# A change to a kernel

A Trainium2 kernel in raw Bass. Each change is traced through the code before it is run; then its result is given, and at the end why.

## The inputs

From the reference program:

~~~python
D_MODEL = 1024
BATCH = 1
SEQ = 256
DEPTH = 2
N_MIXERS = 2
N_CONV_LAYERS = (DEPTH + 1) // 2
N_ATTN_LAYERS = DEPTH // 2
D_FF = 2816
CONV_WIDTH = 3
HEAD_DIM = 64
N_Q_HEADS = D_MODEL // HEAD_DIM
N_KV_HEADS = 4
GROUP = N_Q_HEADS // N_KV_HEADS
WINDOW = 128
BLOCK = 128
ROPE_THETA = 10000.0
RMS_EPS = 1e-6
kernel_name = "hybrid_shortconv_swa_sink_macaron"
_drawn_inputs = setup_inputs
def setup_inputs(seed: int = 0) -> dict:
    key = jax.random.key(seed)
    ks = jax.random.split(key, 20)
    D, F = D_MODEL, D_FF
    qkv_w = (N_Q_HEADS + 2 * N_KV_HEADS) * HEAD_DIM
    def nrm(k, shape, fan_in):
        return jax.random.normal(k, shape, jnp.float32) * (fan_in ** -0.5)
    def gain(k, shape):
        return 1.0 + 0.05 * jax.random.normal(k, shape, jnp.float32)
    x = jax.random.normal(ks[0], (BATCH, SEQ, D), jnp.float32)
    positions = jnp.broadcast_to(jnp.arange(SEQ, dtype=jnp.int32)[None, :], (BATCH, SEQ))
    return {
        "x": x,
        "positions": positions,
        "ln_ff1": gain(ks[1], (DEPTH, D)),
        "w_ff1_in": nrm(ks[2], (DEPTH, D, 2 * F), D),
        "w_ff1_out": nrm(ks[3], (DEPTH, F, D), F),
        "ln_mix": gain(ks[4], (DEPTH, D)),
        "ln_ff2": gain(ks[5], (DEPTH, D)),
        "w_ff2_in": nrm(ks[6], (DEPTH, D, 2 * F), D),
        "w_ff2_out": nrm(ks[7], (DEPTH, F, D), F),
        "conv_w_in": nrm(ks[8], (N_CONV_LAYERS, D, 3 * D), D),
        "conv_kernel": nrm(ks[9], (N_CONV_LAYERS, CONV_WIDTH, D), CONV_WIDTH),
        "conv_w_out": nrm(ks[10], (N_CONV_LAYERS, D, D), D),
        "attn_w_qkv": nrm(ks[11], (N_ATTN_LAYERS, D, qkv_w), D),
        "attn_sinks": 0.5 * jax.random.normal(ks[12], (N_ATTN_LAYERS, N_Q_HEADS), jnp.float32),
        "attn_w_o": nrm(ks[13], (N_ATTN_LAYERS, N_Q_HEADS * HEAD_DIM, D), N_Q_HEADS * HEAD_DIM),
        "ln_final": gain(ks[14], (D,)),
    }
def setup_inputs(seed=0):
    import zlib
    import numpy as np
    out = dict(_drawn_inputs(seed))
    spreads = {}
    factors = {'attn_sinks': 8.0}
    for name, (base, spread) in spreads.items():
        noise = np.random.default_rng([zlib.crc32(name.encode()), seed]).standard_normal(out[name].shape)
        drawn = base * np.exp(spread * noise) if base else spread * noise
        out[name] = __import__('jax').numpy.asarray(drawn.astype(out[name].dtype))
    for name, factor in factors.items():
        out[name] = (out[name] * factor).astype(out[name].dtype)
    return out
~~~

## The kernel

This version passes the check below. Parts that the changes do not touch are left out, as marked.

~~~python
from contextlib import ExitStack
import math
import numpy as np
import concourse.bass as bass
from concourse import mybir
F32 = mybir.dt.float32
F32R = mybir.dt.float32r
I32 = mybir.dt.int32
ALU = mybir.AluOpType
ACT = mybir.ActivationFunctionType
AX = mybir.AxisListType
P = 128
D = 1024
SEQ = 256
NT = SEQ // P
KD = D // P
F = 2816
UNIT = 256
NJ = F // UNIT
W = 512
HALF = KD // 2
HD = 64
NKV = 4
NQ = 16
EPS = 1e-6
THETA = 10000.0
NEG = -3.4028234663852886e38
FF, CONV, ATTN = "ff", "conv", "attn"
STAGES = [FF, CONV, FF, FF, ATTN, FF]
IN_UNITS = {FF: NJ, CONV: 3 * D // W, ATTN: (NQ + 2 * NKV) * HD // W}
OUT_UNITS = {FF: NJ, CONV: D // UNIT, ATTN: D // UNIT}
IN_BASE = [sum(IN_UNITS[k] for k in STAGES[:s]) for s in range(len(STAGES) + 1)]
OUT_BASE = [sum(OUT_UNITS[k] for k in STAGES[:s]) for s in range(len(STAGES) + 1)]
FF_INDEX = {0: 0, 2: 1, 3: 2, 5: 3}
WARM_UP = 18
PIECES = 4
LOOP_FROM, LOOP_TURNS = 2, 4
Q = 32
CONV_COLS = [D, 2 * D, D + W, 2 * D + W, 0, W]
ATTN_COLS = [NQ * HD, 0, W]
GAIN_ROWS = len(STAGES) * KD
CONV_ROWS = 3 * KD
def two_pi_parts(count, bits):
    parts, rest = [], 2 * math.pi
    for _ in range(count - 1):
        _, e = math.frexp(rest)
# ... lines 47 to 51 left out
def attention_group(g):
    chunk, r = divmod(g, 6)
    if r < 2:
        return 0, list(range(8 * chunk + r, 8 * chunk + 8, 2))
    first = 8 * chunk + (0, 1, 4, 5)[r - 2]
    return 1, [first, first + 2]
GROUPS = 12
BATCH_LAST = [1, 5, 7, 11]
def exps_through(g):
    return sum(len(attention_group(n)[1]) for n in range(g + 1))
def late_out_at(n, kt):
    return 4 * (n - 2) + 2 * kt
def rope_writes(n):
    return 4 * n if n <= 2 else 8 + 2 * (n - 2)
def build(nc, x_in, positions, ln_ff1, w_ff1_in, w_ff1_out, ln_mix, ln_ff2, w_ff2_in, w_ff2_out,
# ... lines 67 to 70 left out
    gains = [ln_ff1, ln_mix, ln_ff2]
    with ExitStack() as ctx:
        def sb(name, shape, dt=F32):
            return ctx.enter_context(nc.sbuf_tensor(name, shape, dt))
        def sem(name):
            return ctx.enter_context(nc.semaphore(name))
        raw_in = sb("raw_in", [P, KD, W])
        raw_out = sb("raw_out", [P, 2, D])
        in_hi = sb("in_hi", [P, 2, KD, W], F32R)
        in_lo = sb("in_lo", [P, 2, KD, W], F32R)
# ... lines 81 to 83 left out
        xT_hi = sb("xT_hi", [P, KD, SEQ], F32R)
        xT_lo = sb("xT_lo", [P, KD, SEQ], F32R)
# ... lines 86 to 91 left out
        scratch = sb("scratch", [P, 6656])
        ident = sb("ident", [P, P])
        band = sb("band", [P, 2 * P])
        rows = sb("rows", [GAIN_ROWS + CONV_ROWS, P])
        cols = sb("cols", [P, GAIN_ROWS + CONV_ROWS])
# ... lines 97 to 108 left out
        minus_half = sb("minus_half", [P, 1])
        warm = sb("warm", [P, 1])
# ... lines 111 to 123 left out
        PAD = SEQ + 2
        z_feat = scratch[:, 2048:2048 + KD * PAD].rearrange("p (k n) -> p k n", k=KD)
# ... lines 126 to 132 left out
        kT = scratch[:, 4608:5632].rearrange("p (h n) -> p h n", h=NKV)
        pT = scratch[:, 5632:6656].rearrange("p (s n) -> p s n", s=2)
        hT_f = scratch[:, 6144:6656].rearrange("p (k n) -> p k n", k=2)
        g_fin = scratch[:, 0:D]
        fin = scratch[:, D:3 * D].rearrange("p (t n) -> p t n", t=NT)
        acc = [[ctx.enter_context(nc.psum_tensor(f"acc{t}{h}", [P, W], F32)) for h in range(2)] for t in range(NT)]
        proj = [ctx.enter_context(nc.psum_tensor(f"proj{t}", [P, W], F32)) for t in range(NT)]
        tp = [ctx.enter_context(nc.psum_tensor(f"tp{i}", [P, W], F32)) for i in range(2)]
        tp4 = [b[:, :].rearrange("p (k n) -> p k n", k=HALF) for b in tp]
        scores = [acc[0], proj]
        pT_ps = [acc[1][0], tp[0]]
        o_ps = [acc[1][1], tp[1]]
        oT_ps = [0, 1, 0, 0]
        x_landed = [sem(f"x_landed{t}") for t in range(NT)]
        rows_landed = sem("rows_landed")
        pos_landed = sem("pos_landed")
        g_fin_landed = sem("g_fin_landed")
        in_landed = [sem(f"in_landed{q}") for q in range(PIECES)]
        out_landed = [sem(f"out_landed{h}") for h in range(2)]
# ... lines 152 to 155 left out
        proj_done = sem("proj_done")
# ... lines 157 to 160 left out
        xT_ps = sem("xT_ps")
        gained = sem("gained")
        xT_hi_done = sem("xT_hi_done")
        xT_lo_done = sem("xT_lo_done")
# ... lines 165 to 174 left out
        consts_ready = sem("consts_ready")
        cols_ps = sem("cols_ps")
        cols_ready = sem("cols_ready")
# ... lines 178 to 180 left out
        pads_ready = sem("pads_ready")
# ... lines 182 to 210 left out
        stored = sem("stored")
        def gain_of(m, half):
            layer, which = divmod(m, 3)
            at = (2 * which + layer) * KD + half * HALF
            return cols[:, at:at + HALF].unsqueeze(2).to_broadcast([P, HALF, P])
        block = ctx.enter_context(nc.Block())
        @block.sync
        def _(sp):
            def load_in(u, s, col, up=None, pieces=range(PIECES)):
                src = w_in[s].rearrange("(k p) n -> p k n", p=P)
                for q in pieces:
                    if not isinstance(u, int) or u >= 1:
                        sp.wait_ge(in_lo_done, PIECES * (u - 1) + q + 1)
                    ks = slice(2 * q, 2 * q + 2)
                    if up is None:
                        sp.dma_start(raw_in[:, ks, :], src[:, ks, bass.ds(col, W)]).then_inc(in_landed[q], 32)
                    else:
                        for n, at in enumerate((col, up)):
                            sp.dma_start(raw_in[:, ks, n * UNIT:(n + 1) * UNIT],
                                         src[:, ks, bass.ds(at, UNIT)]).then_inc(in_landed[q], 16)
            def load_out(o, s, row):
                for h in range(2):
                    if not isinstance(o, int) or o >= 1:
                        sp.wait_ge(out_lo_done, 2 * (o - 1) + h + 1)
                    sp.dma_start(raw_out[:, h, :], w_out[s][bass.ds(row + h * P, P), :]).then_inc(out_landed[h], 16)
            def first_in(s):
                if s == len(STAGES):
                    return
                col = {FF: 0, CONV: CONV_COLS[0], ATTN: ATTN_COLS[0]}[STAGES[s]]
                load_in(IN_BASE[s], s, col, F if STAGES[s] == FF else None)
            sp.dma_start(x[:, 0, :], x_in[0, 0:P, :]).then_inc(x_landed[0], 16)
            load_in(0, 0, 0, F, (0, 1))
            sp.dma_start(x[:, 1, :], x_in[0, P:2 * P, :]).then_inc(x_landed[1], 16)
            load_in(0, 0, 0, F, (2, 3))
            load_in(1, 0, UNIT, F + UNIT)
            sp.dma_start(sink[:, :], attn_sinks[0].partition_broadcast(P)).then_inc(pos_landed, 16)
            sp.dma_start(freq[:, :], inv_freq).then_inc(pos_landed, 16)
            with nc.allow_non_contiguous_dma(reason="256 positions, four bytes each"):
                sp.dma_start(pos_i[:, :], positions[0].rearrange("(t p) -> p t", p=P)).then_inc(pos_landed, 16)
            for s, kind in enumerate(STAGES):
                u, o = IN_BASE[s], OUT_BASE[s]
                if kind == FF:
                    if s > 0:
                        load_in(u + 1, s, UNIT, F + UNIT)
                    load_out(o, s, 0)
                    with sp.Fori(1, NJ - 1) as j:
                        load_in(u + 1 + j, s, (j + 1) * UNIT, (j + 1) * UNIT + F)
                        load_out(o + j, s, j * UNIT)
                    first_in(s + 1)
# ... lines 260 to 287 left out
        def _(pool):
            pool.memset(ident[:, :], 0.0).then_inc(ident_ready, 1)
            pool.wait_ge(ident_ready, 1)
            pool.affine_select(out=ident[:, :], in_=ident[:, :], compare_op=ALU.not_equal, fill=1.0, base=0,
                               pattern=[[-1, P]], channel_multiplier=1).then_inc(ident_ready, 1)
            pool.memset(minus_half[:, :], -0.5).then_inc(consts_ready, 1)
            pool.memset(band[:, :], 0.0).then_inc(consts_ready, 1)
            pool.wait_ge(consts_ready, 2)
            pool.affine_select(out=band[:, :], in_=band[:, :], compare_op=ALU.is_ge, fill=NEG, base=-1,
                               pattern=[[1, 2 * P]], channel_multiplier=-1).then_inc(consts_ready, 1)
            pool.wait_ge(consts_ready, 3)
            pool.affine_select(out=band[:, :], in_=band[:, :], compare_op=ALU.is_ge, fill=NEG, base=P,
                               pattern=[[-1, 2 * P]], channel_multiplier=1).then_inc(consts_ready, 1)
            pool.memset(z_feat[:, :, 0:2], 0.0).then_inc(pads_ready, 1)
            def rope_sums(n):
                heads = NKV if n < 2 else 8
                a = rope_cos[:, 0:heads * HD].rearrange("p (h e d) -> p h e d", h=heads, e=2)
                b = rope_sin[:, 0:heads * HD].rearrange("p (h e d) -> p h e d", h=heads, e=2)
                pool.wait_ge(rope_ab, n + 1)
                if n >= 4:
                    pool.wait_ge(qk_ps, n - 1)
                if n < 2:
                    dst = kd_tok[:, n, :].rearrange("p (h c e d) -> p c h e d", h=heads, c=2, e=2)
                    dsts = [dst[:, 0], dst[:, 1]]
                else:
                    dsts = [q_tok[:, n % 2, :].rearrange("p (h e d) -> p h e d", h=heads, e=2)]
                for to in dsts:
                    pool.tensor_tensor(to[:, :, 0, :], a[:, :, 0, :], b[:, :, 1, :], ALU.subtract).then_inc(rope_out, 1)
                    pool.tensor_tensor(to[:, :, 1, :], a[:, :, 1, :], b[:, :, 0, :], ALU.add).then_inc(rope_out, 1)
            for m in range(len(STAGES) + 1):
                for t in range(NT):
                    i = 2 * m + t
                    pool.wait_ge(sq_ready, i + 1)
                    pool.tensor_scalar(mean_sq[:, i:i + 1], sq_sum[:, i:i + 1], 1.0 / D, EPS,
                                       ALU.mult, ALU.add).then_inc(mean_ready, 1)
                    pool.wait_ge(mean_ready, i + 1)
                    pool.tensor_tensor(rstd[:, i:i + 1], mean_sq[:, i:i + 1], minus_half[:, :],
                                       ALU.pow).then_inc(rstd_ready, 1)
                if m < len(STAGES) and STAGES[m] == ATTN:
                    for n in range(6):
                        rope_sums(n)
        @block.scalar
        def _(act):
            def split_in(u, slot, pieces):
                for q in pieces:
                    act.wait_ge(in_landed[q], 32 * (u + 1))
                    if q == 0 and (not isinstance(u, int) or u >= 2):
                        act.wait_ge(proj_done, 2 * (u - 1))
                    act.activation(in_hi[:, slot, 2 * q:2 * q + 2, :], raw_in[:, 2 * q:2 * q + 2, :],
                                   ACT.Copy).then_inc(in_hi_done, 1)
            def split_out(o, slot, halves=(0, 1)):
                for h in halves:
                    act.wait_ge(out_landed[h], 16 * (o + 1))
                    if h == 0 and (not isinstance(o, int) or o >= 2):
                        act.wait_ge(out_used, o - 1)
                    act.activation(out_hi[:, slot, h, :], raw_out[:, h, :], ACT.Copy).then_inc(out_hi_done, 1)
            def split_late_out(s, n, halves=(0, 1)):
                slot = (IN_BASE[s + 1] - 1) % 2
                for h in halves:
                    act.wait_ge(out_landed[h], 16 * (OUT_BASE[s] + n + 1))
                    if h == 0:
                        act.wait_ge(proj_done, 2 * IN_BASE[s + 1])
                    k = late_out_at(n, h)
                    act.activation(in_hi[:, slot, k:k + 2, :],
                                   raw_out[:, h, :].rearrange("p (k n) -> p k n", k=2), ACT.Copy).then_inc(out_hi_done, 1)
            def norm_hi(m, t):
                for half in range(2):
                    act.wait_ge(gained, 4 * m + 2 * t + half + 1)
                    act.activation(xT_hi[:, half * HALF:(half + 1) * HALF, t * P:(t + 1) * P],
                                   pair[:, half, :].rearrange("p (k n) -> p k n", k=HALF),
                                   ACT.Copy).then_inc(xT_hi_done, 1)
            def squares(m, t):
                if m == 0:
                    act.wait_ge(x_landed[t], 16)
                else:
                    act.wait_ge(x_ready, 4 * (m - 1) + 2 * t + 2)
                i = 2 * m + t
                if i >= 1:
                    act.wait_ge(sq_ready, i)
                act.activation(gated[:, :], x[:, t, :], ACT.Square, accum_out=sq_sum[:, i:i + 1]).then_inc(sq_ready, 1)
            def silu(c, u, t, first_of=None):
                act.wait_ge(proj_done, 2 * u + t + 1)
                if first_of is not None:
                    act.wait_ge(rstd_ready, 2 * first_of + t + 1)
                    act.wait_ge(sq_ready, 2 * first_of + 2)
                act.activation(silu_buf[:, t, :], proj[t][:, 0:UNIT], ACT.Silu,
                               scale=rstd_col[0][:, t:t + 1]).then_inc(silu_done, 1)
            def hidden_hi(f, j, slot):
                act.wait_ge(hT_moved, (NJ - 1) * f + j + 1)
                act.activation(hT_hi[:, slot, :, :], hT_f[:, :, :], ACT.Copy).then_inc(hT_hi_done, 1)
            def last_hidden_hi(f, slot):
                act.wait_ge(hT_ps, f + 1)
                act.activation(hT_hi[:, slot, :, :].rearrange("p k n -> p (k n)"), tp[0][:, :],
                               ACT.Copy).then_inc(hT_hi_done, 1)
            for n, g in enumerate(gains):
                act.dma_start(rows[n * 2 * KD:(n + 1) * 2 * KD, :],
                              g.rearrange("l (k p) -> (l k) p", p=P)).then_inc(rows_landed, 16)
            act.dma_start(rows[GAIN_ROWS:GAIN_ROWS + CONV_ROWS, :],
                          conv_kernel[0].rearrange("w (k p) -> (w k) p", p=P)).then_inc(rows_landed, 16)
            rstd_col = [None]
            split_in(0, 0, (0,))
            norm_hi(0, 0)
            split_in(0, 0, (1, 2, 3))
            norm_hi(0, 1)
            squares(0, 0)
            squares(0, 1)
            for s, kind in enumerate(STAGES):
                u, o, m = IN_BASE[s], OUT_BASE[s], s
                rstd_col[0] = rstd[:, 2 * m:2 * m + 2]
                next_u = IN_BASE[s + 1] if s + 1 < len(STAGES) else None
                if kind == FF:
                    f, c = FF_INDEX[s], NJ * FF_INDEX[s]
                    if s > 0 and STAGES[s - 1] != FF:
                        act.wait_ge(out_used, o)
                    split_in(u + 1, (u + 1) % 2, (0, 1))
                    silu(c, u, 0, m)
                    split_in(u + 1, (u + 1) % 2, (2, 3))
                    silu(c, u, 1, m)
                    split_out(o, o % 2)
                    if s == 3:
# ... lines 408 to 410 left out
                    def middle(j, par):
                        silu(c + j, u + j, 0)
                        hidden_hi(f, j - 1, (c + par + 1) % 2)
                        split_in(u + j + 1, (u + par + 1) % 2, (0, 1, 2))
                        silu(c + j, u + j, 1)
                        split_in(u + j + 1, (u + par + 1) % 2, (3,))
                        split_out(o + j, (o + par) % 2)
# ... lines 418 to 442 left out
                    def z_to_features(half, t):
                        act.wait_ge(z_ps, 2 * half + t + 1)
                        act.activation(z_feat[:, half * HALF:(half + 1) * HALF, 2 + t * P:2 + (t + 1) * P],
                                       tp4[t], ACT.Copy).then_inc(z_feat_ready, 1)
                    def y_hi_conv(half, t):
                        act.wait_ge(y_f_ready, 2 * half + t + 1)
                        act.activation(y_hi[:, half * HALF:(half + 1) * HALF, t * P:(t + 1) * P],
                                       pair[:, t, :].rearrange("p (k n) -> p k n", k=HALF),
                                       ACT.Copy).then_inc(y_hi_done, 1)
                    def unit(q, pieces):
                        split_in(u + q, (u + q) % 2, pieces)
# ... lines 454 to 482 left out
                    def v_rows(t):
                        act.wait_ge(proj_done, 2 * u + t + 1)
                        act.wait_ge(rstd_ready, 2 * m + t + 1)
                        act.activation(v_tok[:, t, :], proj[t][:, 256:512], ACT.Copy,
                                       scale=rstd_col[0][:, t:t + 1]).then_inc(v_ready, 1)
                    def qk_out(n):
                        act.wait_ge(qk_ps, n + 1)
                        t = n % 2
                        to = kT[:, :, t * P:(t + 1) * P] if n < 2 else \
                            qT[:, HALF * (n // 2 - 1):HALF * (n // 2), t * P:(t + 1) * P]
                        act.activation(to, tp4[t], ACT.Copy).then_inc(qkT_ready, 1)
# ... lines 494 to 501 left out
                    def sink_exps(b):
                        half, t = divmod(b, 2)
                        hs = slice(8 * half, 8 * half + 8)
                        act.wait_ge(sink_arg_ready, b + 1)
                        act.activation(sink_exp[:, t, hs], sink_arg[:, t, hs], ACT.Exp).then_inc(sink_exp_done, 1)
                    def probs_out(g):
                        act.wait_ge(probT_ps, g + 1)
                        if g >= 2:
                            act.wait_ge(pv_done, g - 1)
                        act.activation(pT[:, g % 2, :], pT_ps[g // 6][:, :], ACT.Copy).then_inc(probT_ready, 1)
                    def y_hi_attn(b):
                        act.wait_ge(o_ps_T, b + 1)
                        half, t = divmod(b, 2)
                        act.activation(y_hi[:, half * HALF:(half + 1) * HALF, t * P:(t + 1) * P],
                                       tp4[oT_ps[b]], ACT.Copy).then_inc(y_hi_done, 1)
                    def next_piece(q):
                        split_in(next_u, next_u % 2, (q,))
# ... lines 519 to 578 left out
        def _(dve):
            steps = [0]
            def step(instruction):
                instruction.then_inc(vec_step, 1)
                steps[0] += 1
                dve.wait_ge(vec_step, steps[0])
            def split_in(u, slot, pieces):
                for q in pieces:
                    dve.wait_ge(in_hi_done, PIECES * u + q + 1)
                    dve.tensor_tensor(in_lo[:, slot, 2 * q:2 * q + 2, :], raw_in[:, 2 * q:2 * q + 2, :],
                                      in_hi[:, slot, 2 * q:2 * q + 2, :].bitcast(F32),
                                      ALU.subtract).then_inc(in_lo_done, 1)
            def split_out(o, slot, halves=(0, 1)):
                for h in halves:
                    dve.wait_ge(out_hi_done, 2 * o + h + 1)
                    dve.tensor_tensor(out_lo[:, slot, h, :], raw_out[:, h, :], out_hi[:, slot, h, :].bitcast(F32),
                                      ALU.subtract).then_inc(out_lo_done, 1)
            def split_late_out(s, n, halves=(0, 1)):
                slot = (IN_BASE[s + 1] - 1) % 2
# ... lines 598 to 615 left out
            def norm_lo(m, t):
                norm_gain(m, t)
                norm_rest(m, t)
            def norm_gain(m, t):
                for half in range(2):
                    n = 4 * m + 2 * t + half
                    dve.wait_ge(xT_ps, n + 1)
                    if n >= 2:
                        dve.wait_ge(xT_lo_done, n - 1)
                    dve.tensor_tensor(pair[:, half, :].rearrange("p (k n) -> p k n", k=HALF), tp4[half],
                                      gain_of(m, half), ALU.mult).then_inc(gained, 1)
            def norm_rest(m, t):
                for half in range(2):
                    n = 4 * m + 2 * t + half
                    ks, ts = slice(half * HALF, (half + 1) * HALF), slice(t * P, (t + 1) * P)
                    dve.wait_ge(xT_hi_done, n + 1)
                    dve.tensor_tensor(xT_lo[:, ks, ts], pair[:, half, :].rearrange("p (k n) -> p k n", k=HALF),
                                      xT_hi[:, ks, ts].bitcast(F32), ALU.subtract).then_inc(xT_lo_done, 1)
            def hidden(c, t, after=None):
                dve.wait_ge(silu_done, 2 * c + t + 1)
                if after is not None:
                    dve.wait_ge(*after)
                dve.scalar_tensor_tensor(out=hid_buf[:, t, :], in0=proj[t][:, UNIT:2 * UNIT],
                                         scalar=rstd_col[0][:, t:t + 1], in1=silu_buf[:, t, :],
                                         op0=ALU.mult, op1=ALU.mult).then_inc(h_ready, 1)
            def move_hidden(c):
                dve.wait_ge(h_ready, 2 * c + 2)
                for b in range(P // Q):
                    for a in range(P // Q):
                        last = dve.transpose(
                            hT_f[a * Q:(a + 1) * Q, :, :].rearrange("p k (t n) -> p k t n", t=NT)[:, :, :, b * Q:(b + 1) * Q],
                            hid_buf[b * Q:(b + 1) * Q, :, :].rearrange("p t (k n) -> p k t n", k=2)[:, :, :, a * Q:(a + 1) * Q])
                last.then_inc(hT_moved, 1)
            def hidden_lo(c, slot):
                dve.wait_ge(hT_hi_done, c + 1)
                dve.tensor_tensor(hT_lo[:, slot, :, :], hT_f[:, :, :],
                                  hT_hi[:, slot, :, :].bitcast(F32), ALU.subtract).then_inc(hT_lo_done, 1)
            def last_hidden_lo(c, slot):
                dve.wait_ge(hT_hi_done, c + 1)
                dve.tensor_tensor(hT_lo[:, slot, :, :].rearrange("p k n -> p (k n)"), tp[0][:, :],
                                  hT_hi[:, slot, :, :].rearrange("p k n -> p (k n)").bitcast(F32),
                                  ALU.subtract).then_inc(hT_lo_done, 1)
            def rope_angles():
# ... lines 659 to 670 left out
                step(dve.scalar_tensor_tensor(out=turns[:, :, :], in0=angle[:, :, :], scalar=-1.0,
                                              in1=angle[:, :, :], op0=ALU.mult, op1=ALU.max))
                dve.tensor_scalar(turns[:, :, :], turns[:, :, :], -1.0, math.pi / 2, ALU.mult, ALU.add).then_inc(trig_arg, 1)
                dve.tensor_scalar(neg_sink[:, :], sink[:, :], -1.0, None, ALU.mult).then_inc(vec_step, 1)
                steps[0] += 1
            rstd_col = [None]
            dve.wait_ge(cols_ps, 1)
            dve.tensor_copy(cols[:, :], proj[1][:, 0:GAIN_ROWS + CONV_ROWS]).then_inc(cols_ready, 1)
            dve.wait_ge(cols_ready, 1)
            norm_gain(0, 0)
            split_in(0, 0, (0,))
            norm_rest(0, 0)
            split_in(0, 0, (1, 2, 3))
            norm_lo(0, 1)
            for s, kind in enumerate(STAGES):
                u, o, m = IN_BASE[s], OUT_BASE[s], s
                rstd_col[0] = rstd[:, 2 * m:2 * m + 2]
                next_u = IN_BASE[s + 1] if s + 1 < len(STAGES) else None
                if kind == FF:
                    f, c = FF_INDEX[s], NJ * FF_INDEX[s]
                    split_in(u + 1, (u + 1) % 2, (0, 1))
                    hidden(c, 0, (hT_ps, f) if f else None)
                    split_in(u + 1, (u + 1) % 2, (2, 3))
                    hidden(c, 1)
                    move_hidden(c)
                    split_out(o, o % 2)
                    def middle(j, par):
                        hidden(c + j, 0, (hT_moved, (NJ - 1) * f + j))
                        hidden_lo(c + j - 1, (c + par + 1) % 2)
                        split_in(u + j + 1, (u + par + 1) % 2, (0, 1, 2))
                        hidden(c + j, 1)
                        split_in(u + j + 1, (u + par + 1) % 2, (3,))
                        move_hidden(c + j)
                        split_out(o + j, (o + par) % 2)
# ... lines 705 to 752 left out
                    def y_lo_conv(half, t):
                        ks, ts = slice(half * HALF, (half + 1) * HALF), slice(t * P, (t + 1) * P)
                        dve.wait_ge(y_hi_done, 2 * half + t + 1)
                        dve.tensor_tensor(y_lo[:, ks, ts], pair[:, t, :].rearrange("p (k n) -> p k n", k=HALF),
                                          y_hi[:, ks, ts].bitcast(F32), ALU.subtract).then_inc(y_lo_done, 1)
                    def unit(q, pieces):
                        split_in(u + q, (u + q) % 2, pieces)
# ... lines 760 to 817 left out
                    def sink_args(b):
                        half, t = divmod(b, 2)
                        hs = slice(8 * half, 8 * half + 8)
                        dve.wait_ge(neg_max_ready, BATCH_LAST[b] + 1)
                        dve.tensor_tensor(sink_arg[:, t, hs], neg_max[:, t, hs], neg_sink[:, hs],
                                          ALU.subtract).then_inc(sink_arg_ready, 1)
# ... lines 824 to 841 left out
                    def y_lo_attn(b):
                        half, t = divmod(b, 2)
                        ks, ts = slice(half * HALF, (half + 1) * HALF), slice(t * P, (t + 1) * P)
                        dve.wait_ge(y_hi_done, 4 + b + 1)
                        dve.tensor_tensor(y_lo[:, ks, ts], tp4[oT_ps[b]], y_hi[:, ks, ts].bitcast(F32),
                                          ALU.subtract).then_inc(y_lo_done, 1)
# ... lines 848 to 853 left out
                    def next_piece(q):
                        split_in(next_u, next_u % 2, (q,))
# ... lines 856 to 912 left out
        def _(pe):
            def project(m, u, t, slot, ks=range(KD), first=False, fresh=False):
                if 0 in ks and not first and not fresh:
                    pe.wait_ge(in_lo_done, PIECES * (u + 1))
                for k in ks:
                    if first and k % HALF == 0:
                        pe.wait_ge(xT_lo_done, 4 * m + 2 * t + k // HALF + 1)
                    if (fresh or first and t == 0) and k % 2 == 0:
                        pe.wait_ge(in_lo_done, PIECES * u + k // 2 + 1)
                    x_hi, x_lo = (a[:, k, t * P:(t + 1) * P] for a in (xT_hi, xT_lo))
                    pe.matmul(proj[t][:, :], x_hi, in_hi[:, slot, k, :], start=(k == 0), stop=False)
                    pe.matmul(proj[t][:, :], x_hi, in_lo[:, slot, k, :], start=False, stop=False)
                    last = pe.matmul(proj[t][:, :], x_lo, in_hi[:, slot, k, :], start=False, stop=(k == KD - 1))
                if KD - 1 in ks:
                    last.then_inc(proj_done, 1)
# ... lines 928 to 939 left out
            def down_hidden(c, o, t, h_slot, slot, parts=range(6), start=False, stop=False, halves=(0, 1)):
                for part in parts:
                    kt, n = divmod(part, 3)
                    last = down(*(a[:, h_slot, kt, t * P:(t + 1) * P] for a in (hT_hi, hT_lo)), t, slot, kt,
                                start=(start and kt == 0), stop=(stop and kt == 1), passes=(n,), halves=halves)
                return last
# ... lines 946 to 954 left out
            def transpose_x(m, t):
                for half in range(2):
                    if m == 0:
                        pe.wait_ge(x_landed[t], 16)
                    else:
                        pe.wait_ge(x_ready, 4 * (m - 1) + 2 * t + half + 1)
                    if t == 1:
                        pe.wait_ge(gained, 4 * m + half + 1)
                    for n in range(HALF):
                        k = half * HALF + n
                        last = pe.transpose(tp[half][:, n * P:(n + 1) * P], x[:, t, k * P:(k + 1) * P], ident[:, :])
                    last.then_inc(xT_ps, 1)
            def transpose_hidden(c):
                pe.wait_ge(h_ready, 2 * c + 2)
                for kt in range(2):
                    for t in range(NT):
                        last = pe.transpose(tp[0][:, kt * SEQ + t * P:kt * SEQ + (t + 1) * P],
                                            hid_buf[:, t, kt * P:(kt + 1) * P], ident[:, :])
                last.then_inc(hT_ps, 1)
            def transpose_rows(rows_of, bank, done):
                for n in range(HALF):
                    last = pe.transpose(tp[bank][:, n * P:(n + 1) * P], rows_of[:, n * P:(n + 1) * P], ident[:, :])
                last.then_inc(done, 1)
            pe.wait_ge(ident_ready, 2)
            transpose_x(0, 0)
            pe.wait_ge(rows_landed, 16 * (len(gains) + 1))
            n_rows = GAIN_ROWS + CONV_ROWS
            pe.transpose(proj[1][:, 0:n_rows], rows[:, :], ident[0:n_rows, 0:n_rows]).then_inc(cols_ps, 1)
            for _ in range(WARM_UP):
                pe.transpose(acc[0][0][:, 0:P], ident[:, :], ident[:, :])
            for s, kind in enumerate(STAGES):
                u, o, m = IN_BASE[s], OUT_BASE[s], s
                last_stage = s + 1 == len(STAGES)
                project(m, u, 0, u % 2, range(0, HALF), first=True)
                transpose_x(m, 1)
                project(m, u, 0, u % 2, range(HALF, KD), first=True)
                project(m, u, 1, u % 2, first=True)
                if kind == FF:
                    c = NJ * FF_INDEX[s]
                    def middle(j, par, start=False):
                        for t in range(NT):
                            pe.wait_ge(h_ready, 2 * (c + j - 1) + t + 1)
                            project(m, u + j, t, (u + par) % 2, fresh=(start and t == 0))
                        pe.wait_ge(hT_lo_done, c + j)
                        pe.wait_ge(out_lo_done, 2 * (o + j))
                        for t in range(NT):
                            last = down_hidden(c + j - 1, o + j - 1, t, (c + par + 1) % 2, (o + par + 1) % 2, start=start)
                        last.then_inc(out_used, 1)
                    middle(1, 1, start=True)
                    with pe.Fori(0, LOOP_TURNS) as i:
                        for b in range(2):
                            middle(LOOP_FROM + 2 * i + b, b)
# ... lines 1007 to 1030 left out
                    def unit(q, t, *free):
                        for semaphore, count in free:
                            pe.wait_ge(semaphore, count)
                        project(m, u + q, t, (u + q) % 2, fresh=(q == 1 and t == 0))
                    def transpose_z(half, t):
                        pe.wait_ge(z_ready, 2 * half + t + 1)
                        if half == 1:
                            pe.wait_ge(z_feat_ready, t + 1)
                        transpose_rows(z_tok[:, t, :], t, z_ps)
                    def transpose_b(half, t):
                        pe.wait_ge(c_ready, 4 + 2 * half + t + 1)
                        if half == 0:
                            pe.wait_ge(z_feat_ready, 2 + t + 1)
                        else:
                            pe.wait_ge(y_f_ready, t + 1)
                        transpose_rows(c_tok[:, t, :], t, b_ps)
# ... lines 1047 to 1063 left out
                    def queries(n, t, ks=range(KD)):
                        if 0 in ks:
                            pe.wait_ge(rope_ab, 2 * (n - 1) + t + 1)
                            if n == 1:
                                pe.wait_ge(v_ready, t + 1)
                        project(m, u + n, t, (u + n) % 2, ks, fresh=(n == 1 and t == 0))
                    def transpose_qk(n):
                        pe.wait_ge(rope_out, rope_writes(n + 1))
                        if n >= 2:
                            pe.wait_ge(qkT_ready, n - 1)
                        if n >= 4:
                            pe.wait_ge(y_lo_done, 4 + 1)
                        transpose_rows((kd_tok if n < 2 else q_tok)[:, n % 2, :], n % 2, qk_ps)
# ... lines 1077 to 1186 left out
_INS = ["x", "positions", "ln_ff1", "w_ff1_in", "w_ff1_out", "ln_mix", "ln_ff2", "w_ff2_in", "w_ff2_out",
        "conv_w_in", "conv_kernel", "conv_w_out", "attn_w_qkv", "attn_sinks", "attn_w_o", "ln_final"]
def kernel(**inputs):
# ... lines 1190 to 1196 left out
    for name, a in given.items():
        arrays[f"in_{name}"] = a
        args.append(nc.dram_tensor(f"in_{name}", a.shape, mybir.dt.from_np(a.dtype), kind="ExternalInput").ap())
    args.append(nc.dram_tensor("out_0", (1, SEQ, D), F32, kind="ExternalOutput").ap())
# ... lines 1201 to 1204 left out
~~~

## The check

Each version is built for the chip and then run in the instruction-level simulator with its race detector on. The run must end, and the outputs must be finite and agree with the reference within bounds. A version can fail by a data race, a semaphore race, a deadlock, NaN or inf, wrong values, a read of memory that it has not written, or a refusal by the build. The simulator fills memory that was never written with NaN and refuses most reads of bytes that still belong to an earlier tile. The race detector takes semaphore waits and drains, with what follows from them, as order. Queue order serves between TensorE's matmuls and transposes, except in the row-tile case below; on another engine it does not order a compute instruction's write after an earlier compute instruction's read, whatever the distance. It also counts as data races, when nothing orders them, two engines on one PSUM bank and 32-partition quadrant, reads included; two matmuls from different row tiles of one tiling mode into one bank and quadrant; and two Pool instructions in which different Q7 cores both read or both write the same 16 partitions, the cores being counted from each operand's start partition. A wait on an engine's compute instruction covers its earlier compute instructions. Most reads of SBUF or PSUM bytes last written under another tensor's name are refused, padding included.

## Change 1, to the kernel above

~~~diff
--- before.py
+++ after.py
@@ -32,7 +32,7 @@
 IN_BASE = [sum(IN_UNITS[k] for k in STAGES[:s]) for s in range(len(STAGES) + 1)]
 OUT_BASE = [sum(OUT_UNITS[k] for k in STAGES[:s]) for s in range(len(STAGES) + 1)]
 FF_INDEX = {0: 0, 2: 1, 3: 2, 5: 3}
-WARM_UP = 18
+WARM_UP = 7
 PIECES = 4
 LOOP_FROM, LOOP_TURNS = 2, 4
 Q = 32
@@ -133,6 +133,9 @@
         kT = scratch[:, 4608:5632].rearrange("p (h n) -> p h n", h=NKV)
         pT = scratch[:, 5632:6656].rearrange("p (s n) -> p s n", s=2)
         hT_f = scratch[:, 6144:6656].rearrange("p (k n) -> p k n", k=2)
+        raw_next = scratch[:, 0:KD * W].rearrange("p (k n) -> p k n", k=KD)
+        x0g = scratch[:, 4096:5120].rearrange("p (k n) -> p k n", k=KD)
+        warm_src = scratch[:, 5120:5248]
         g_fin = scratch[:, 0:D]
         fin = scratch[:, D:3 * D].rearrange("p (t n) -> p t n", t=NT)
         acc = [[ctx.enter_context(nc.psum_tensor(f"acc{t}{h}", [P, W], F32)) for h in range(2)] for t in range(NT)]
@@ -144,7 +147,12 @@
         o_ps = [acc[1][1], tp[1]]
         oT_ps = [0, 1, 0, 0]
         x_landed = [sem(f"x_landed{t}") for t in range(NT)]
+        first_rows_landed = sem("first_rows_landed")
         rows_landed = sem("rows_landed")
+        warm_ready = sem("warm_ready")
+        x0g_ready = sem("x0g_ready")
+        x0_hi_done = sem("x0_hi_done")
+        x0_lo_done = sem("x0_lo_done")
         pos_landed = sem("pos_landed")
         g_fin_landed = sem("g_fin_landed")
         in_landed = [sem(f"in_landed{q}") for q in range(PIECES)]
@@ -216,17 +224,17 @@
         block = ctx.enter_context(nc.Block())
         @block.sync
         def _(sp):
-            def load_in(u, s, col, up=None, pieces=range(PIECES)):
+            def load_in(u, s, col, up=None, pieces=range(PIECES), to=raw_in, free=True):
                 src = w_in[s].rearrange("(k p) n -> p k n", p=P)
                 for q in pieces:
-                    if not isinstance(u, int) or u >= 1:
+                    if free:
                         sp.wait_ge(in_lo_done, PIECES * (u - 1) + q + 1)
                     ks = slice(2 * q, 2 * q + 2)
                     if up is None:
                         sp.dma_start(raw_in[:, ks, :], src[:, ks, bass.ds(col, W)]).then_inc(in_landed[q], 32)
                     else:
                         for n, at in enumerate((col, up)):
-                            sp.dma_start(raw_in[:, ks, n * UNIT:(n + 1) * UNIT],
+                            sp.dma_start(to[:, ks, n * UNIT:(n + 1) * UNIT],
                                          src[:, ks, bass.ds(at, UNIT)]).then_inc(in_landed[q], 16)
             def load_out(o, s, row):
                 for h in range(2):
@@ -239,10 +247,10 @@
                 col = {FF: 0, CONV: CONV_COLS[0], ATTN: ATTN_COLS[0]}[STAGES[s]]
                 load_in(IN_BASE[s], s, col, F if STAGES[s] == FF else None)
             sp.dma_start(x[:, 0, :], x_in[0, 0:P, :]).then_inc(x_landed[0], 16)
-            load_in(0, 0, 0, F, (0, 1))
+            load_in(0, 0, 0, F, (0, 1), free=False)
             sp.dma_start(x[:, 1, :], x_in[0, P:2 * P, :]).then_inc(x_landed[1], 16)
-            load_in(0, 0, 0, F, (2, 3))
-            load_in(1, 0, UNIT, F + UNIT)
+            load_in(0, 0, 0, F, (2, 3), free=False)
+            load_in(1, 0, UNIT, F + UNIT, to=raw_next, free=False)
             sp.dma_start(sink[:, :], attn_sinks[0].partition_broadcast(P)).then_inc(pos_landed, 16)
             sp.dma_start(freq[:, :], inv_freq).then_inc(pos_landed, 16)
             with nc.allow_non_contiguous_dma(reason="256 positions, four bytes each"):
@@ -253,6 +261,8 @@
                     if s > 0:
                         load_in(u + 1, s, UNIT, F + UNIT)
                     load_out(o, s, 0)
+                    if s == 0:
+                        sp.wait_ge(proj_done, 1)
                     with sp.Fori(1, NJ - 1) as j:
                         load_in(u + 1 + j, s, (j + 1) * UNIT, (j + 1) * UNIT + F)
                         load_out(o + j, s, j * UNIT)
@@ -298,7 +308,6 @@
             pool.wait_ge(consts_ready, 3)
             pool.affine_select(out=band[:, :], in_=band[:, :], compare_op=ALU.is_ge, fill=NEG, base=P,
                                pattern=[[-1, 2 * P]], channel_multiplier=1).then_inc(consts_ready, 1)
-            pool.memset(z_feat[:, :, 0:2], 0.0).then_inc(pads_ready, 1)
             def rope_sums(n):
                 heads = NKV if n < 2 else 8
                 a = rope_cos[:, 0:heads * HD].rearrange("p (h e d) -> p h e d", h=heads, e=2)
@@ -323,17 +332,19 @@
                     pool.wait_ge(mean_ready, i + 1)
                     pool.tensor_tensor(rstd[:, i:i + 1], mean_sq[:, i:i + 1], minus_half[:, :],
                                        ALU.pow).then_inc(rstd_ready, 1)
+                if m < len(STAGES) and STAGES[m] == CONV:
+                    pool.memset(z_feat[:, :, 0:2], 0.0).then_inc(pads_ready, 1)
                 if m < len(STAGES) and STAGES[m] == ATTN:
                     for n in range(6):
                         rope_sums(n)
         @block.scalar
         def _(act):
-            def split_in(u, slot, pieces):
+            def split_in(u, slot, pieces, raw=raw_in):
                 for q in pieces:
                     act.wait_ge(in_landed[q], 32 * (u + 1))
                     if q == 0 and (not isinstance(u, int) or u >= 2):
                         act.wait_ge(proj_done, 2 * (u - 1))
-                    act.activation(in_hi[:, slot, 2 * q:2 * q + 2, :], raw_in[:, 2 * q:2 * q + 2, :],
+                    act.activation(in_hi[:, slot, 2 * q:2 * q + 2, :], raw[:, 2 * q:2 * q + 2, :],
                                    ACT.Copy).then_inc(in_hi_done, 1)
             def split_out(o, slot, halves=(0, 1)):
                 for h in halves:
@@ -352,7 +363,7 @@
                                    raw_out[:, h, :].rearrange("p (k n) -> p k n", k=2), ACT.Copy).then_inc(out_hi_done, 1)
             def norm_hi(m, t):
                 for half in range(2):
-                    act.wait_ge(gained, 4 * m + 2 * t + half + 1)
+                    act.wait_ge(gained, 4 * m + 2 * t + half - 1)
                     act.activation(xT_hi[:, half * HALF:(half + 1) * HALF, t * P:(t + 1) * P],
                                    pair[:, half, :].rearrange("p (k n) -> p k n", k=HALF),
                                    ACT.Copy).then_inc(xT_hi_done, 1)
@@ -379,18 +390,25 @@
                 act.wait_ge(hT_ps, f + 1)
                 act.activation(hT_hi[:, slot, :, :].rearrange("p k n -> p (k n)"), tp[0][:, :],
                                ACT.Copy).then_inc(hT_hi_done, 1)
+            def first_hi(half):
+                act.wait_ge(x0g_ready, half + 1)
+                ks = slice(half * HALF, (half + 1) * HALF)
+                act.activation(xT_hi[:, ks, 0:P], x0g[:, ks, :], ACT.Copy).then_inc(x0_hi_done, 1)
             for n, g in enumerate(gains):
                 act.dma_start(rows[n * 2 * KD:(n + 1) * 2 * KD, :],
-                              g.rearrange("l (k p) -> (l k) p", p=P)).then_inc(rows_landed, 16)
+                              g.rearrange("l (k p) -> (l k) p", p=P)).then_inc(rows_landed if n else first_rows_landed, 16)
             act.dma_start(rows[GAIN_ROWS:GAIN_ROWS + CONV_ROWS, :],
                           conv_kernel[0].rearrange("w (k p) -> (w k) p", p=P)).then_inc(rows_landed, 16)
             rstd_col = [None]
-            split_in(0, 0, (0,))
-            norm_hi(0, 0)
-            split_in(0, 0, (1, 2, 3))
+            act.wait_ge(consts_ready, 1)
+            act.activation(warm[:, :], minus_half[:, :], ACT.Silu)
+            split_in(0, 0, (0, 1))
+            squares(0, 0)
             norm_hi(0, 1)
-            squares(0, 0)
+            split_in(0, 0, (2, 3))
             squares(0, 1)
+            for half in range(2):
+                first_hi(half)
             for s, kind in enumerate(STAGES):
                 u, o, m = IN_BASE[s], OUT_BASE[s], s
                 rstd_col[0] = rstd[:, 2 * m:2 * m + 2]
@@ -399,9 +417,10 @@
                     f, c = FF_INDEX[s], NJ * FF_INDEX[s]
                     if s > 0 and STAGES[s - 1] != FF:
                         act.wait_ge(out_used, o)
-                    split_in(u + 1, (u + 1) % 2, (0, 1))
+                    raw = raw_in if s > 0 else raw_next
+                    split_in(u + 1, (u + 1) % 2, (0, 1), raw)
                     silu(c, u, 0, m)
-                    split_in(u + 1, (u + 1) % 2, (2, 3))
+                    split_in(u + 1, (u + 1) % 2, (2, 3), raw)
                     silu(c, u, 1, m)
                     split_out(o, o % 2)
                     if s == 3:
@@ -582,10 +601,10 @@
                 instruction.then_inc(vec_step, 1)
                 steps[0] += 1
                 dve.wait_ge(vec_step, steps[0])
-            def split_in(u, slot, pieces):
+            def split_in(u, slot, pieces, raw=raw_in):
                 for q in pieces:
                     dve.wait_ge(in_hi_done, PIECES * u + q + 1)
-                    dve.tensor_tensor(in_lo[:, slot, 2 * q:2 * q + 2, :], raw_in[:, 2 * q:2 * q + 2, :],
+                    dve.tensor_tensor(in_lo[:, slot, 2 * q:2 * q + 2, :], raw[:, 2 * q:2 * q + 2, :],
                                       in_hi[:, slot, 2 * q:2 * q + 2, :].bitcast(F32),
                                       ALU.subtract).then_inc(in_lo_done, 1)
             def split_out(o, slot, halves=(0, 1)):
@@ -620,15 +639,15 @@
                 for half in range(2):
                     n = 4 * m + 2 * t + half
                     dve.wait_ge(xT_ps, n + 1)
-                    if n >= 2:
-                        dve.wait_ge(xT_lo_done, n - 1)
+                    if n >= 4:
+                        dve.wait_ge(xT_lo_done, n - 3)
                     dve.tensor_tensor(pair[:, half, :].rearrange("p (k n) -> p k n", k=HALF), tp4[half],
                                       gain_of(m, half), ALU.mult).then_inc(gained, 1)
             def norm_rest(m, t):
                 for half in range(2):
                     n = 4 * m + 2 * t + half
                     ks, ts = slice(half * HALF, (half + 1) * HALF), slice(t * P, (t + 1) * P)
-                    dve.wait_ge(xT_hi_done, n + 1)
+                    dve.wait_ge(xT_hi_done, n - 1)
                     dve.tensor_tensor(xT_lo[:, ks, ts], pair[:, half, :].rearrange("p (k n) -> p k n", k=HALF),
                                       xT_hi[:, ks, ts].bitcast(F32), ALU.subtract).then_inc(xT_lo_done, 1)
             def hidden(c, t, after=None):
@@ -674,23 +693,39 @@
                 dve.tensor_scalar(neg_sink[:, :], sink[:, :], -1.0, None, ALU.mult).then_inc(vec_step, 1)
                 steps[0] += 1
             rstd_col = [None]
+            def first_gain(half):
+                dve.wait_ge(xT_ps, half + 1)
+                ks = slice(half * HALF, (half + 1) * HALF)
+                dve.tensor_tensor(x0g[:, ks, :], tp4[half], gain_of(0, half), ALU.mult).then_inc(x0g_ready, 1)
+            def first_lo(half):
+                dve.wait_ge(x0_hi_done, half + 1)
+                ks = slice(half * HALF, (half + 1) * HALF)
+                dve.tensor_tensor(xT_lo[:, ks, 0:P], x0g[:, ks, :], xT_hi[:, ks, 0:P].bitcast(F32),
+                                  ALU.subtract).then_inc(x0_lo_done, 1)
+            dve.memset(warm_src, 1.0).then_inc(warm_ready, 1)
             dve.wait_ge(cols_ps, 1)
-            dve.tensor_copy(cols[:, :], proj[1][:, 0:GAIN_ROWS + CONV_ROWS]).then_inc(cols_ready, 1)
+            dve.tensor_copy(cols[:, 0:2 * KD], proj[1][:, 0:2 * KD]).then_inc(cols_ready, 1)
             dve.wait_ge(cols_ready, 1)
-            norm_gain(0, 0)
-            split_in(0, 0, (0,))
-            norm_rest(0, 0)
-            split_in(0, 0, (1, 2, 3))
+            first_gain(0)
+            first_gain(1)
+            dve.wait_ge(cols_ps, 2)
+            dve.tensor_copy(cols[:, 2 * KD:], proj[1][:, 2 * KD:GAIN_ROWS + CONV_ROWS]).then_inc(cols_ready, 1)
+            dve.wait_ge(cols_ready, 2)
+            split_in(0, 0, (0, 1))
             norm_lo(0, 1)
+            split_in(0, 0, (2, 3))
+            for half in range(2):
+                first_lo(half)
             for s, kind in enumerate(STAGES):
                 u, o, m = IN_BASE[s], OUT_BASE[s], s
                 rstd_col[0] = rstd[:, 2 * m:2 * m + 2]
                 next_u = IN_BASE[s + 1] if s + 1 < len(STAGES) else None
                 if kind == FF:
                     f, c = FF_INDEX[s], NJ * FF_INDEX[s]
-                    split_in(u + 1, (u + 1) % 2, (0, 1))
+                    raw = raw_in if s > 0 else raw_next
+                    split_in(u + 1, (u + 1) % 2, (0, 1), raw)
                     hidden(c, 0, (hT_ps, f) if f else None)
-                    split_in(u + 1, (u + 1) % 2, (2, 3))
+                    split_in(u + 1, (u + 1) % 2, (2, 3), raw)
                     hidden(c, 1)
                     move_hidden(c)
                     split_out(o, o % 2)
@@ -916,8 +951,8 @@
                     pe.wait_ge(in_lo_done, PIECES * (u + 1))
                 for k in ks:
                     if first and k % HALF == 0:
-                        pe.wait_ge(xT_lo_done, 4 * m + 2 * t + k // HALF + 1)
-                    if (fresh or first and t == 0) and k % 2 == 0:
+                        pe.wait_ge(xT_lo_done, 4 * m + 2 * t + k // HALF - 1)
+                    if (fresh or first and (t == 0 or m == 0)) and k % 2 == 0:
                         pe.wait_ge(in_lo_done, PIECES * u + k // 2 + 1)
                     x_hi, x_lo = (a[:, k, t * P:(t + 1) * P] for a in (xT_hi, xT_lo))
                     pe.matmul(proj[t][:, :], x_hi, in_hi[:, slot, k, :], start=(k == 0), stop=False)
@@ -958,8 +993,10 @@
                         pe.wait_ge(x_landed[t], 16)
                     else:
                         pe.wait_ge(x_ready, 4 * (m - 1) + 2 * t + half + 1)
-                    if t == 1:
-                        pe.wait_ge(gained, 4 * m + half + 1)
+                    if t == 1 and m == 0:
+                        pe.wait_ge(x0g_ready, half + 1)
+                    elif t == 1:
+                        pe.wait_ge(gained, 4 * m + half - 1)
                     for n in range(HALF):
                         k = half * HALF + n
                         last = pe.transpose(tp[half][:, n * P:(n + 1) * P], x[:, t, k * P:(k + 1) * P], ident[:, :])
@@ -975,19 +1012,40 @@
                 for n in range(HALF):
                     last = pe.transpose(tp[bank][:, n * P:(n + 1) * P], rows_of[:, n * P:(n + 1) * P], ident[:, :])
                 last.then_inc(done, 1)
+            def project_whole(ks):
+                for k in ks:
+                    if k % HALF == 0:
+                        pe.wait_ge(x0g_ready, k // HALF + 1)
+                    if k % 2 == 0:
+                        pe.wait_ge(in_landed[k // 2], 32)
+                    last = pe.matmul(proj[0][:, :], x0g[:, k, :], raw_in[:, k, :], start=(k == 0), stop=(k == KD - 1))
+                if KD - 1 in ks:
+                    last.then_inc(proj_done, 1)
+            def transpose_cols(n_rows):
+                pe.transpose(proj[1][:, 0:n_rows], rows[0:n_rows, :], ident[0:n_rows, 0:n_rows]).then_inc(cols_ps, 1)
+            pe.wait_ge(warm_ready, 1)
+            for _ in range(WARM_UP):
+                pe.matmul(acc[0][0][:, 0:P], warm_src, warm_src, start=True, stop=True)
             pe.wait_ge(ident_ready, 2)
+            pe.wait_ge(first_rows_landed, 16)
+            transpose_cols(2 * KD)
             transpose_x(0, 0)
-            pe.wait_ge(rows_landed, 16 * (len(gains) + 1))
-            n_rows = GAIN_ROWS + CONV_ROWS
-            pe.transpose(proj[1][:, 0:n_rows], rows[:, :], ident[0:n_rows, 0:n_rows]).then_inc(cols_ps, 1)
-            for _ in range(WARM_UP):
-                pe.transpose(acc[0][0][:, 0:P], ident[:, :], ident[:, :])
+            project_whole(range(0, 1))
+            pe.wait_ge(rows_landed, 16 * len(gains))
+            pe.wait_ge(cols_ready, 1)
+            transpose_cols(GAIN_ROWS + CONV_ROWS)
             for s, kind in enumerate(STAGES):
                 u, o, m = IN_BASE[s], OUT_BASE[s], s
                 last_stage = s + 1 == len(STAGES)
-                project(m, u, 0, u % 2, range(0, HALF), first=True)
+                if s == 0:
+                    project_whole(range(1, HALF))
+                else:
+                    project(m, u, 0, u % 2, range(0, HALF), first=True)
                 transpose_x(m, 1)
-                project(m, u, 0, u % 2, range(HALF, KD), first=True)
+                if s == 0:
+                    project_whole(range(HALF, KD))
+                else:
+                    project(m, u, 0, u % 2, range(HALF, KD), first=True)
                 project(m, u, 1, u % 2, first=True)
                 if kind == FF:
                     c = NJ * FF_INDEX[s]
@@ -1000,6 +1058,8 @@
                         for t in range(NT):
                             last = down_hidden(c + j - 1, o + j - 1, t, (c + par + 1) % 2, (o + par + 1) % 2, start=start)
                         last.then_inc(out_used, 1)
+                    if s == 0:
+                        pe.wait_ge(x0_lo_done, 2)
                     middle(1, 1, start=True)
                     with pe.Fori(0, LOOP_TURNS) as i:
                         for b in range(2):
~~~

### Trace

1. Hunks in order.
- `WARM_UP` goes from 18 to 7.
- New views of `scratch`: `raw_next` at columns 0:4096, `x0g` at 4096:5120, `warm_src` at 5120:5248.
- New semaphores: `first_rows_landed`, `warm_ready`, `x0g_ready`, `x0_hi_done`, `x0_lo_done`.
- SP: `load_in` takes `to` and `free`. Unit 0 and unit 1 are loaded with `free=False`, unit 1 into `raw_next`. A wait `proj_done >= 1` is added before the stage 0 loop.
- Pool: the `z_feat` pad memset moves to the CONV stage.
- ACT: `split_in` takes `raw`, and `norm_hi` counts drop by 2. A warm Silu, `first_hi` and a new prologue order are added. The gain-row DMA semaphores are split.
- DVE: `split_in` takes `raw`, norm counts drop by 2, and `first_gain`, `first_lo`, the `warm_src` memset and a two-part `cols` copy are added.
- PE: `project` and `transpose_x` counts change. `project_whole`, `transpose_cols`, matmul warm-up and a wait on `x0_lo_done` are added.

2. Shifted counts. `gained`, `xT_hi_done` and `xT_lo_done` no longer receive n = 0 and 1, so event n brings the count to n-1.
- `norm_hi(0,1)` waits 1, then 2: correct.
- `norm_gain` at n=4 reuses `pair[:,0]`, last read by `norm_rest` at n=2, whose count is 1. The code waits `n - 3` = 1: correct.
- `norm_rest` at n=2 waits for 1.
- `project(0,0,1,first=True)` waits 1 and 2. At m=1, t=0 it waits 3 and 4, the counts of n=4 and 5.
- `transpose_x(1,1)` waits `gained` 3 and 4: correct.
At m=0 there is no earlier reader of `pair` from the first tile, because `x0g` replaces it. The printed counts agree.

3. Prologue on PE and DVE: is there a cycle?
- PE waits `warm_ready` 1 from the DVE memset, then `ident_ready` 2, then `first_rows_landed` 16. It transposes rows 0:16 (`cols_ps` 1), then x tile 0 (`xT_ps` 1 and 2).
- DVE copies 16 columns (`cols_ready` 1) and does both `first_gain` calls (`x0g_ready` 1, 2).
- PE does k=0 of `project_whole`. It then waits `rows_landed` 48, met by two gain DMAs and one kernel DMA at 16 each, and `cols_ready` 1, and transposes 72 rows (`cols_ps` 2).
- DVE copies the rest and splits pieces 0 and 1, which need ACT's first two `in_hi_done`.
- ACT's `norm_hi(0,1)` needs `gained`, which needs `xT_ps` 3. That needs PE's k=1..3, which need only `in_landed`.
No step waits on a later one.

4. PSUM. `proj[1]` is read by DVE for columns 0:16, and the second transpose waits `cols_ready` 1. The t=1 projection overwrites `proj[1]` only after `xT_lo_done` 1, which follows the second `cols` copy on DVE (`cols_ready` 2 is waited on first). `proj[0]` holds the fp32 group; the transposes between its matmuls go to `proj[1]`, `tp[0]` and `tp[1]`, so its written bits survive. Banks are kept apart.

5. New reads of SBUF. `warm_src` is written by the DVE memset and PE waits for it. `minus_half` is the first Pool instruction incrementing `consts_ready`, and ACT waits for 1. `gain_of(0, half)` uses columns 0:8, inside the 16 copied. Tile 0 of `xT_lo` is first read in `middle(1, 1)`, behind `x0_lo_done >= 2`, which itself follows `x0_hi_done` 2. Each has a writer and an order.

6. Pads. The memset of `z_feat` columns 2048 onward overlaps `raw_next`. It now follows `rstd` of m=1, hence `sq_ready` 3 and 4, hence `x_ready`, whose writers come after DVE's unit 1 split. Code in `taps` and `residual` is partly left out; nothing printed contradicts this.

7. `raw_in` reuse. Unit 2 is loaded over unit 0. SP waits `in_lo_done` 4+q+1, later than DVE's unit 0 reads, and `in_lo` of a piece follows its `in_hi`. PE's direct reads of `raw_in` are covered by `sp.wait_ge(proj_done, 1)`, because that increment is on the k=7 matmul. The data side of this reuse is closed.

8. `in_landed`. Which increments can meet `act.wait_ge(in_landed[q], 32 * (u + 1))` for u=0? Before the change, `load_in(1, ...)` waited `in_lo_done >= q + 1` before issuing piece q. That required ACT's u=0 wait on `in_landed[q]` to have passed, so unit 0's two increments of 16 were the only ones possible. After the change the call is `load_in(1, 0, UNIT, F + UNIT, to=raw_next, free=False)`, and `if free:` skips the wait. SP issues for piece 0: two DMAs of unit 0 (16 + 16 on `in_landed[0]`), then, with no wait in between, two DMAs of unit 1 (16 + 16 on the same `in_landed[0]`). The same holds for q = 1, 2 and 3.

9. Does the queue order those completions? All are SP DMAs on one hardware queue. The Trainium skill's page "DMA: Bandwidth & Descriptors" says completion is not FIFO per issuing engine. It also says that two DMAs in flight sharing one semaphore can let a wait pass before the earlier one has fully landed, and asks for one semaphore per in-flight slot. So `in_landed[0] >= 32` can be made up of one unit 0 half and one unit 1 half, or of engine-wise parts of all four.

10. Who is exposed? ACT's `split_in(0, 0, (0, 1))` and `(2, 3)` wait 32 and read `raw_in`. PE's `pe.wait_ge(in_landed[k // 2], 32)` in `project_whole` reads `raw_in` directly. Could another wait order unit 1's issue after these? The SP instructions before it are x loads and unit 0 loads, with no wait in any; `sp.wait_ge(proj_done, 1)` comes later, after the unit 1 issue. Separate destinations protect the bytes of `raw_next`, not the meaning of the count. The suspicion stands.

11. Remaining uses of `in_landed`. Unit 1's wait for 64 needs all four DMAs, since unit 2's are held by `in_lo_done` 4+q+1; it is sound. `rows_landed` is waited on only at its full total of 48, and the first gain rows have a semaphore of their own. Only the u=0 threshold is ambiguous.

12. Weighing. The recounted norms, the PE prologue, the PSUM banks and the scratch overlap close on printed lines. The one fault is the wait for 32 on `in_landed[q]`, which increments of unit 0 and unit 1 can both meet, and nothing orders them on any schedule. The possible early read of `raw_in` follows from the same fault. The forecast is a semaphore race on `in_landed` at the start of stage 0. The remaining doubt is whether the detector treats DMAs of one queue as completing in order.

Verdict before the run: it fails with a semaphore race (chance of passing: 17 in 100).

### Result

The version failed with a semaphore race.

~~~text
SemaphoreRace: SP (I-62) increments semaphore 110:in_landed0 from 32 to 48 and is not ordered after Activation (I-762)'s wait for it >= 32, which can be met by SP (I-53) (incremented it to 16), SP (I-54) (incremented it to 32) and also by SP (I-54) (incremented it to 32) and this update: on hardware the wait may pass after either.
~~~

## Trying a fix

Steps 8 to 10 found it. SP (I-62) is a unit 1 half raising `in_landed0` from 32 to 48, unordered after Activation (I-762)'s wait for 32. Units 0 and 1 need separate completion semaphores; because unit 1 leaves `in_landed`, later thresholds drop by 32.

~~~diff
--- before.py
+++ after.py
@@ -157,4 +157,5 @@
         g_fin_landed = sem("g_fin_landed")
         in_landed = [sem(f"in_landed{q}") for q in range(PIECES)]
+        next_landed = [sem(f"next_landed{q}") for q in range(PIECES)]
         out_landed = [sem(f"out_landed{h}") for h in range(2)]
         in_hi_done = sem("in_hi_done")
@@ -225,5 +226,5 @@
         @block.sync
         def _(sp):
-            def load_in(u, s, col, up=None, pieces=range(PIECES), to=raw_in, free=True):
+            def load_in(u, s, col, up=None, pieces=range(PIECES), to=raw_in, free=True, landed=in_landed):
                 src = w_in[s].rearrange("(k p) n -> p k n", p=P)
                 for q in pieces:
@@ -236,5 +237,5 @@
                         for n, at in enumerate((col, up)):
                             sp.dma_start(to[:, ks, n * UNIT:(n + 1) * UNIT],
-                                         src[:, ks, bass.ds(at, UNIT)]).then_inc(in_landed[q], 16)
+                                         src[:, ks, bass.ds(at, UNIT)]).then_inc(landed[q], 16)
             def load_out(o, s, row):
                 for h in range(2):
@@ -251,5 +252,5 @@
             sp.dma_start(x[:, 1, :], x_in[0, P:2 * P, :]).then_inc(x_landed[1], 16)
             load_in(0, 0, 0, F, (2, 3), free=False)
-            load_in(1, 0, UNIT, F + UNIT, to=raw_next, free=False)
+            load_in(1, 0, UNIT, F + UNIT, to=raw_next, free=False, landed=next_landed)
             sp.dma_start(sink[:, :], attn_sinks[0].partition_broadcast(P)).then_inc(pos_landed, 16)
             sp.dma_start(freq[:, :], inv_freq).then_inc(pos_landed, 16)
@@ -342,5 +343,10 @@
             def split_in(u, slot, pieces, raw=raw_in):
                 for q in pieces:
-                    act.wait_ge(in_landed[q], 32 * (u + 1))
+                    if raw is raw_next:
+                        act.wait_ge(next_landed[q], 32)
+                    elif isinstance(u, int) and u == 0:
+                        act.wait_ge(in_landed[q], 32)
+                    else:
+                        act.wait_ge(in_landed[q], 32 * u)
                     if q == 0 and (not isinstance(u, int) or u >= 2):
                         act.wait_ge(proj_done, 2 * (u - 1))
~~~

Only unit 0 can now meet the waits for 32 on `in_landed[q]`. Unit 2 is held by `in_lo_done` and, for the direct reads on PE, by `proj_done >= 1`; it raises the count to 64, which is 32 * u. Unit 1 keeps its early load into `raw_next`. Four semaphores are added. The risks are a left-out wait on `in_landed` with the old count, and a scratch overlap in left-out code; both look unlikely. Chance of passing: 84 in 100.

The patched version passed the check.

The run confirms the cure under the check, though the patched version was not run on a chip: unit 1's DMAs count on `next_landed[q]`, so no unordered increment can fill unit 0's wait. No order is added and the early load stays; the cost is four semaphores. Giving unit 0 the separate semaphores would also do, but PE's wait in `project_whole` would have to move too. The lowered thresholds were not tested alone. The forecast guessed at left-out lines for other waits and for scratch overlaps.

## Why change 1 failed

The deciding rule is in the Trainium skill's page "DMA: Bandwidth & Descriptors": DMAs in flight that share a semaphore can fill the count before the earlier one has landed. Before the change, `sp.wait_ge(in_lo_done, PIECES * (u - 1) + q + 1)` protected ACT's wait for 32, since unit 1's piece q went out only after ACT's wait and DVE's split. With `free=False` that wait is gone, so on a chip ACT or PE could read `raw_in` before all of unit 0's piece has landed, though that was not run.

The trace in hindsight. The forecast was right. Steps 8 to 10 decided it: the skipped wait, the four increments of 16 on one semaphore, and the two exposed readers, ACT and PE. The message names only the ACT reader.

The recount agrees: 16 * 3 = 48 for `rows_landed`, 64 for unit 1's old wait, 4 + q + 1 for unit 2, and shifted norm counts of n - 1.

Step 6 rested partly on left-out lines for the `x_ready` writers and the calls of `squares`. The failing run settles the doubt in step 12: for ACT's wait for 32, the detector does not take the increments of these DMAs of one queue as ordered. The patched version keeps the recounts, the prologue and the scratch views, so the check accepts those together.

To carry over. When a change removes the wait that held back the next DMA on a shared semaphore, giving it a separate destination is not enough: check whether its increments can meet an earlier threshold on that semaphore.
